# A change to a kernel

A Trainium2 kernel in Tile for eight cores. Each change is traced through the code before it is run; then its result is given, and at the end why.

## The reference

~~~python
import jax, jax.numpy as jnp
from jax import lax
import numpy as np
D_MODEL = 2048
BATCH = 1
SEQ = 512
DEPTH = 1
CHUNK = 64
LEFT_CHUNKS = 8
BAND = LEFT_CHUNKS + 1
D_MIX = D_MODEL
D_ATTN = D_MIX // 2
D_CONV = D_MIX - D_ATTN
HEAD_DIM = 64
N_HEADS = D_ATTN // HEAD_DIM
REL_CLIP = 256
N_REL = 2 * REL_CLIP + 1
CONV_WIDTH = 3
D_IN_PROJ = 3 * D_ATTN + 3 * D_CONV
N_GROUPS = 4
EXPERTS_PER_GROUP = 8
N_EXPERTS = N_GROUPS * EXPERTS_PER_GROUP
TOP_K_INNER = 2
D_EXPERT = 512
MOE_BLOCK = 128
EPS = 1e-6
NEG_INF = -1e30
kernel_name = "hymba_chunk_attn_shortconv_hiermoe"
def rmsnorm(x, g):
    xf = x.astype(jnp.float32)
    y = xf * lax.rsqrt(jnp.mean(xf * xf, axis=-1, keepdims=True) + EPS)
    return (y * g.astype(jnp.float32)).astype(x.dtype)
def chunk_attention(q, k, v, rel_bias):
    b, s = q.shape[0], q.shape[1]
    nc = s // CHUNK
    qc = q.reshape(b, nc, CHUNK, N_HEADS, HEAD_DIM)
    pad = ((0, 0), (LEFT_CHUNKS, 0), (0, 0), (0, 0), (0, 0))
    kp = jnp.pad(k.reshape(b, nc, CHUNK, N_HEADS, HEAD_DIM), pad)
    vp = jnp.pad(v.reshape(b, nc, CHUNK, N_HEADS, HEAD_DIM), pad)
    k_band = jnp.concatenate([kp[:, o:o + nc] for o in range(BAND)], axis=2)
    v_band = jnp.concatenate([vp[:, o:o + nc] for o in range(BAND)], axis=2)
    qi = jnp.arange(CHUNK)[:, None]
    kj = jnp.arange(BAND * CHUNK)[None, :]
    dist = LEFT_CHUNKS * CHUNK + qi - kj
    idx = jnp.clip(dist, -REL_CLIP, REL_CLIP) + REL_CLIP
    bias = rel_bias[:, idx].astype(jnp.float32)
    key_chunk = jnp.arange(nc)[:, None] - LEFT_CHUNKS + (jnp.arange(BAND * CHUNK) // CHUNK)[None, :]
    valid = key_chunk >= 0
    scale = HEAD_DIM ** -0.5
    scores = jnp.einsum('bnqhd,bnkhd->bnhqk', qc, k_band).astype(jnp.float32) * scale + bias
    scores = jnp.where(valid[None, :, None, None, :], scores, jnp.float32(NEG_INF))
    p = jax.nn.softmax(scores, axis=-1).astype(v.dtype)
    o = jnp.einsum('bnhqk,bnkhd->bnqhd', p, v_band)
    return o.reshape(b, s, N_HEADS * HEAD_DIM)
def short_conv(bg, cg, u, w):
    z = cg * u
    y = lax.conv_general_dilated(
        z, w[:, None, :], window_strides=(1,), padding=[(CONV_WIDTH - 1, 0)],
        dimension_numbers=('NWC', 'WIO', 'NWC'), feature_group_count=D_CONV)
    return bg * y
def hier_moe(h, w_rg, b_rg, w_re, b_re, w_gate, w_up, w_down):
    bsz, s, d = h.shape
    t = bsz * s
    xt = h.reshape(t, d)
    tok = jnp.arange(t)
    glog = (xt @ w_rg + b_rg).astype(jnp.float32)
    gprob = jax.nn.softmax(glog, axis=-1)
    g_sel = jnp.argmax(glog, axis=-1).astype(jnp.int32)
    p_g = gprob[tok, g_sel]
    elog = (xt @ w_re + b_re).astype(jnp.float32).reshape(t, N_GROUPS, EXPERTS_PER_GROUP)
    elog_g = elog[tok, g_sel]
    top_v, top_i = lax.top_k(elog_g, TOP_K_INNER)
    w_tok = p_g[:, None] * jax.nn.softmax(top_v, axis=-1)
    eid = g_sel[:, None] * EXPERTS_PER_GROUP + top_i.astype(jnp.int32)
    n = t * TOP_K_INNER
    flat_e = eid.reshape(-1)
    flat_w = w_tok.reshape(-1)
    flat_tok = (jnp.arange(n) // TOP_K_INNER).astype(jnp.int32)
    order = jnp.argsort(flat_e, stable=True)
    se, stok, sw = flat_e[order], flat_tok[order], flat_w[order]
    counts = jnp.bincount(flat_e, length=N_EXPERTS).astype(jnp.int32)
    starts = jnp.cumsum(counts) - counts
    pcounts = (counts + MOE_BLOCK - 1) // MOE_BLOCK * MOE_BLOCK
    pends = jnp.cumsum(pcounts)
    pstarts = pends - pcounts
    dest = pstarts[se] + jnp.arange(n, dtype=jnp.int32) - starts[se]
    n_blocks = -(-n // MOE_BLOCK) + N_EXPERTS
    npad = n_blocks * MOE_BLOCK
    buf_tok = jnp.full((npad,), t, dtype=jnp.int32).at[dest].set(stok)
    buf_w = jnp.zeros((npad,), jnp.float32).at[dest].set(sw)
    block_e = jnp.minimum(
        jnp.searchsorted(pends, jnp.arange(n_blocks, dtype=jnp.int32) * MOE_BLOCK, side='right'),
        N_EXPERTS - 1).astype(jnp.int32)
    xpad = jnp.concatenate([xt, jnp.zeros((1, d), xt.dtype)], axis=0)
    xb = xpad[buf_tok].reshape(n_blocks, MOE_BLOCK, d)
    def expert_block(args):
        xblk, e = args
        a = jax.nn.silu(xblk @ w_gate[e]) * (xblk @ w_up[e])
        return a @ w_down[e]
    yb = lax.map(expert_block, (xb, block_e))
    y = yb.reshape(npad, d) * buf_w[:, None].astype(xt.dtype)
    out = jnp.zeros((t + 1, d), xt.dtype).at[buf_tok].add(y)[:t]
    return out.reshape(bsz, s, d)
def setup_float32(seed: int = 0) -> dict:
    key = jax.random.key(0)
    ks = jax.random.split(key, 18)
    f32 = jnp.float32
    nrm = lambda k, shape, sc: (jax.random.normal(k, shape, f32) * sc).astype(f32)
    return {
        "x": nrm(ks[0], (BATCH, SEQ, D_MODEL), 1.0),
        "norm1": 1.0 + nrm(ks[1], (DEPTH, D_MODEL), 0.02),
        "w_in": nrm(ks[2], (DEPTH, D_MODEL, D_IN_PROJ), D_MODEL ** -0.5),
        "rel_bias": nrm(ks[3], (DEPTH, N_HEADS, N_REL), 0.1),
        "conv_w": nrm(ks[4], (DEPTH, CONV_WIDTH, D_CONV), CONV_WIDTH ** -0.5),
        "g_out_attn": 1.0 + nrm(ks[5], (DEPTH, D_ATTN), 0.02),
        "g_out_conv": 1.0 + nrm(ks[6], (DEPTH, D_CONV), 0.02),
        "w_out": nrm(ks[7], (DEPTH, D_MIX, D_MODEL), D_MIX ** -0.5),
        "norm2": 1.0 + nrm(ks[8], (DEPTH, D_MODEL), 0.02),
        "w_router_group": nrm(ks[9], (DEPTH, D_MODEL, N_GROUPS), D_MODEL ** -0.5),
        "b_router_group": nrm(ks[10], (DEPTH, N_GROUPS), 0.01),
        "w_router_expert": nrm(ks[11], (DEPTH, D_MODEL, N_EXPERTS), D_MODEL ** -0.5),
        "b_router_expert": nrm(ks[12], (DEPTH, N_EXPERTS), 0.01),
        "w_gate": nrm(ks[13], (DEPTH, N_EXPERTS, D_MODEL, D_EXPERT), D_MODEL ** -0.5),
        "w_up": nrm(ks[14], (DEPTH, N_EXPERTS, D_MODEL, D_EXPERT), D_MODEL ** -0.5),
        "w_down": nrm(ks[15], (DEPTH, N_EXPERTS, D_EXPERT, D_MODEL), D_EXPERT ** -0.5),
        "norm_final": 1.0 + nrm(ks[16], (D_MODEL,), 0.02),
    }
def reference_float32(x, norm1, w_in, rel_bias, conv_w, g_out_attn, g_out_conv, w_out, norm2,
              w_router_group, b_router_group, w_router_expert, b_router_expert,
              w_gate, w_up, w_down, norm_final):
    b, s, _ = x.shape
    for l in range(DEPTH):
        h = rmsnorm(x, norm1[l])
        proj = h @ w_in[l]
        q, k, v, bg, cg, u = jnp.split(proj, 6, axis=-1)
        q = q.reshape(b, s, N_HEADS, HEAD_DIM)
        k = k.reshape(b, s, N_HEADS, HEAD_DIM)
        v = v.reshape(b, s, N_HEADS, HEAD_DIM)
        a_out = chunk_attention(q, k, v, rel_bias[l])
        c_out = short_conv(bg, cg, u, conv_w[l])
        mix = jnp.concatenate([rmsnorm(a_out, g_out_attn[l]), rmsnorm(c_out, g_out_conv[l])], axis=-1)
        x = x + mix @ w_out[l]
        h2 = rmsnorm(x, norm2[l])
        x = x + hier_moe(h2, w_router_group[l], b_router_group[l], w_router_expert[l],
                         b_router_expert[l], w_gate[l], w_up[l], w_down[l])
    return rmsnorm(x, norm_final)
_drawn_inputs = setup_float32
def setup_float32(seed=0):
    import zlib
    import numpy as np
    out = dict(_drawn_inputs(seed))
    spreads = {}
    factors = {'g_out_attn': 2.93,
     'g_out_conv': 3.88,
     'norm2': 2.875,
     'b_router_group': 6.654,
     'b_router_expert': 7.548,
     'norm_final': 2.907}
    for name, (base, spread) in spreads.items():
        noise = np.random.default_rng([zlib.crc32(name.encode()), seed]).standard_normal(out[name].shape)
        drawn = base * np.exp(spread * noise) if base else spread * noise
        out[name] = __import__('jax').numpy.asarray(drawn.astype(out[name].dtype))
    for name, factor in factors.items():
        out[name] = (out[name] * factor).astype(out[name].dtype)
    return out
def setup_inputs():
    return {k: jnp.asarray(v).astype(jnp.bfloat16) for k, v in setup_float32(0).items()}
def reference(**inputs):
    out = reference_float32(**{k: v.astype(jnp.float32) for k, v in inputs.items()})
    return jax.tree.map(lambda v: v.astype(jnp.bfloat16), out)
~~~

## The kernel

This version passes the check below. Parts that the changes do not touch are left out, as marked.

~~~python
from contextlib import ExitStack
import concourse.bass as bass
from concourse import mybir
from concourse.libnrt import PhysicalAddress, get_dma_mask_from_physical, logical_to_physical_core_id
from concourse.masks import make_identity
AX = ("core_a", "core_b", "hbm")
F32 = mybir.dt.float32
F32R = mybir.dt.float32r
BF = mybir.dt.bfloat16
F16 = mybir.dt.float16
I32 = mybir.dt.int32
U32 = mybir.dt.uint32
ACT = mybir.ActivationFunctionType
ALU = mybir.AluOpType
XL = mybir.AxisListType
P = 128
NJ = 4
KT = 16
D = 2048
CAP = 96
NWIN = (512 - 1) // CAP
EPS = 1e-6
GROUPS = [list(range(8))]
# ... lines 24 to 38 left out
def kernel(tc, ins, outs):
    nc = tc.nc
    pid = nc.partition_id()
    x2d = ins["x"][0]
    out2d = outs[0][0]
    def bcast(cc, out, in_, mode, pattern):
        sem = free_sems.pop(0)
        n = cc.remote_dma_broadcast_einops(out, in_, remote_sem=sem, **{mode: pattern})
        return sem, n, out
    def arrive(cc, *sent):
        for sem, n, out in sent:
            cc.wait_inc(sem, n, acquire=[out])
    def rsq(ap):
        e = mhalf[:, 0:4] if len(ap.shape) == 2 else mhalf[:].rearrange("p (a b) -> p a b", a=2)
        nc.gpsimd.tensor_tensor(out=ap, in0=ap, in1=e, op=ALU.pow)
    relx = nc.dram_tensor("relx", [2, 768], BF)
    h2d = nc.dram_tensor("h2d", [512, D], BF)
    yd = nc.dram_tensor("yd", [8 * 4 * CAP, 256], BF)
    yv = yd[:, :].rearrange("(r e s) c -> r e s c", r=8, e=4)
    es = ExitStack()
    with es:
        es.enter_context(tc.manual_schedule(engines={mybir.EngineType.PE, mybir.EngineType.SP}))
# ... lines 61 to 63 left out
        W = es.enter_context(tc.sbuf_pool(name="W", bufs=1))
        PS = es.enter_context(tc.psum_pool(name="PS", bufs=1))
        def slot(i, shape, dt, name):
            return W.tile(shape, dt, name=name, tag=f"s{i}")
        def bank(tag, shape, dt=F32, name="pb"):
            return PS.tile(shape, dt, name=name, tag=tag, bufs=2 if tag in ("t", "s") else 1)
        early = const.tile([P, 1], F32, name="early")
# ... lines 71 to 75 left out
        rel = work.tile([2, 768], BF, name="rel", bufs=1)
# ... lines 77 to 79 left out
        pvec = work.tile([21, P], BF, name="pvec", bufs=1)
# ... lines 81 to 100 left out
        def alloc_w(kind, e, s):
            d, shape = {"g": (wg, [P, KT, 512]), "u": (wu, [P, KT, 512]), "d": (wd, [P, 4, D])}[kind]
            d[e] = slot(s, shape, BF, f"w{kind}{e}")
            return d[e]
        def after(inst, *others):
            for o in others:
                tc.add_manual_dep(inst.ins, o.ins.name, mybir.DependencyInfo(
                    mybir.DependencyClass.Sync, mybir.DependencyReason.DATA), reason="dma pacing")
        pieces = []
        def load_w(kind, e, s, gate=None, half=None):
            t = {"g": wg, "u": wu, "d": wd}[kind][e] if half == 1 else alloc_w(kind, e, s)
            v = {"g": ins["w_gate"], "u": ins["w_up"], "d": ins["w_down"]}[kind][0, e]
            v = v.rearrange("(k p) f -> p k f", p=P)
            for i in range(8) if half is None else range(4 * half, 4 * half + 4):
                if kind == "d":
                    k, c = i // 2, slice((i % 2) * 1024, (i % 2) * 1024 + 1024)
                    d = nc.sync.dma_start(t[:, k, c], v[:, k, c])
                else:
                    d = nc.sync.dma_start(t[:, 2 * i:2 * i + 2], v[:, 2 * i:2 * i + 2])
                if gate is not None:
                    after(d, gate)
                if len(pieces) >= 4:
                    after(d, pieces[-4])
                pieces.append(d)
# ... lines 125 to 128 left out
        identb = const.tile([P, P], BF, name="identb")
        make_identity(nc, identb[:])
        identf = const.tile([P, P], F32, name="identf")
        make_identity(nc, identf[:])
        identr = const.tile([P, P], F32R, name="identr")
        nc.vector.tensor_copy(identr[:], identf[:])
        onesf = const.tile([P, P], F32, name="onesf")
        nc.vector.memset(onesf[:], 1.0)
        onesr = const.tile([P, P], F32R, name="onesr")
        nc.vector.tensor_copy(onesr[:], onesf[:])
        onesb = const.tile([P, P], BF, name="onesb")
        nc.vector.memset(onesb[:], 1.0)
        mhalf = const.tile([P, 8], F32, name="mhalf")
        nc.vector.memset(mhalf[:], -0.5)
        mixT = mid.tile([P, 2, 512], F32R, name="mixT")
        stat = mid.tile([P, 2, NJ], F32, name="stat")
        stA = mid.tile([P, 2, 8, NJ], F32, name="stA")
# ... lines 146 to 150 left out
        pcol = const.tile([P, 21], F32, name="pcol")
        nc.vector.tensor_copy(pcol[:], pv_ps[:])
        g1 = pcol[:, 0:16]
        cw = pcol[:, 16:19]
        gac = pcol[:, 19:21]
        def warm(n):
            wps = bank("s", [P, P], F32, "wps")
            for _ in range(n):
                nc.tensor.matmul(wps[:], lhsT=identb[:], rhs=identb[:], start=True, stop=True)
        xh = slot(1, [P, KT, 512], BF, "xh")
        xl = slot(2, [P, KT, 512], BF, "xl")
        def xpose(k):
            tp = bank("t", [P, 512], BF, "tp")
            for j in range(NJ):
                nc.tensor.transpose(tp[:, j * P:(j + 1) * P], xs[:, j, k * P:(k + 1) * P], identb[:])
            nc.scalar.activation(xh[:, k], tp[:], ACT.Copy, scale=g1[:, k:k + 1])
            nc.vector.scalar_tensor_tensor(out=xl[:, k], in0=tp[:], scalar=g1[:, k:k + 1],
                                           in1=xh[:, k], op0=ALU.mult, op1=ALU.subtract)
        def inproj(dst, w, s, k, cols=slice(0, 512)):
            nc.tensor.matmul(dst, lhsT=w[:, k, s], rhs=xh[:, k, cols], start=(k == 0), stop=False)
            nc.tensor.matmul(dst, lhsT=w[:, k, s], rhs=xl[:, k, cols], start=False, stop=(k == KT - 1))
        ss = work.tile([P, NJ, 4], F32, name="ss", bufs=1)
        junk = scr[:, 2048:3072].bitcast(BF)
        def square(n):
            q, j = n // 4, n % 4
            qs = slice(512 * q, 512 * q + 512)
            nc.scalar.activation(junk[:, qs], xs[:, j, qs], ACT.Square, accum_out=ss[:, j, q:q + 1])
        acts = ExitStack()
        acts.enter_context(tc.manual_schedule(engines={mybir.EngineType.Activation}))
# ... lines 180 to 193 left out
        rx = work.tile([P, NJ], F32, name="rx", bufs=1)
# ... lines 195 to 197 left out
        for s in range(3):
            for k in range(KT - 4, KT):
                inproj(pqkv[s][:], wiA, s, k)
            if s == 0:
                rb = work.tile([P, 512], F32, name="rb", bufs=1)
                dgs = work.tile([P, NJ, P], F32, name="dgs", bufs=1, tag="B")
# ... lines 204 to 216 left out
        rev32 = work.tile([P, P], F32, name="rev32", bufs=1, tag="A")
# ... lines 218 to 220 left out
        rev = work.tile([P, P], F32R, name="rev", bufs=1)
# ... lines 222 to 224 left out
        kT = work.tile([P, 512], F32R, name="kT", bufs=1)
# ... lines 226 to 230 left out
        vT = work.tile([P, 512], F32R, name="vT", bufs=1, tag="A")
# ... lines 232 to 234 left out
        todo = [(pc, 1, k) for k in range(KT)] + [(pu, 2, k) for k in range(KT)]
        def fill(n):
            for _ in range(n):
                if todo:
                    d, s, k = todo.pop(0)
                    inproj(d[:], wiB, s, k)
        av = work.tile([P, NJ, P], F32R, name="av", bufs=1, tag="C")
        st = {}
        def scores(n):
# ... lines 244 to 250 left out
            nm = work.tile([P, 1], F32, name="nm")
            nc.vector.tensor_reduce(out=nm[:], in_=sp[:, :w], axis=XL.X, op=ALU.max, negate=True)
            pe = work.tile([P, 512], F32R, name="pe")
            sm = work.tile([P, 1], F32, name="sm")
            nc.scalar.activation(pe[:, :w], sp[:, :w], ACT.Exp, bias=nm[:], scale=1.0, accum_out=sm[:])
            rs = work.tile([P, 1], F32, name="rs")
            nc.vector.reciprocal(rs[:], sm[:])
            st[n] = (pe, rs)
        def ptrans(n):
            i = n // 2
            pe, rs = st[n]
            tps = bank("t", [P, 512], F32R, "tps")
            for kk in range(i + 1):
                nc.tensor.transpose(tps[:, kk * P:(kk + 1) * P], pe[:, kk * P:(kk + 1) * P], identr[:])
            pT = work.tile([P, 512], F32R, name="pT")
            nc.vector.tensor_copy(pT[:, :(i + 1) * P], tps[:, :(i + 1) * P])
            st[n] = (pT, rs)
        def attnv(n):
            i, h = n // 2, n % 2
            pT, rs = st.pop(n)
            ov = bank("m", [P, 64], F32, "ov")
            for kk in range(i + 1):
                nc.tensor.matmul(ov[:], lhsT=pT[:, kk * P:(kk + 1) * P],
                                 rhs=vt[:, kk * P + 64 * h:kk * P + 64 * h + 64],
                                 start=(kk == 0), stop=(kk == i))
            nc.vector.tensor_scalar(out=av[:, i, 64 * h:64 * h + 64], in0=ov[:], scalar1=rs[:],
                                    scalar2=None, op0=ALU.mult)
        scores(0)
        vps = bank("t", [P, 512], F32R, "vps")
        vt = work.tile([P, 512], F32R, name="vt", bufs=1)
# ... lines 281 to 297 left out
        sqa = work.tile([P, 512], F32R, name="sqa", bufs=1, tag="B")
# ... lines 299 to 303 left out
        xsl = mid.tile([P, NJ, 256], BF, name="xsl")
# ... lines 305 to 307 left out
        g2b = const.tile([P, 256], BF, name="g2b")
        nc.sync.dma_start(g2b[:], ins["norm2"][0:1, :].to_broadcast([P, 256]))
        gfb = const.tile([P, 256], BF, name="gfb")
        nc.sync.dma_start(gfb[:], ins["norm_final"][:].unsqueeze(0).to_broadcast([P, 256]))
        rbias = const.tile([P, 36], BF, name="rbias")
        nc.sync.dma_start(rbias[:, 0:4], ins["b_router_group"][0:1, :].to_broadcast([P, 4]))
        nc.sync.dma_start(rbias[:, 4:36], ins["b_router_expert"][0:1, :].to_broadcast([P, 32]))
        wrb = const.tile([P, 2, 36], BF, name="wrb")
        nc.sync.dma_start(wrb[:, :, 0:4], ins["w_router_group"][0].rearrange("(k p) e -> p k e", p=P))
        nc.sync.dma_start(wrb[:, :, 4:36], ins["w_router_expert"][0].rearrange("(k p) e -> p k e", p=P))
        wr = const.tile([P, 2, 36], F32, name="wr")
        nc.gpsimd.tensor_copy(wr[:], wrb[:])
        tri = const.tile([P, P], BF, name="tri")
# ... lines 321 to 323 left out
        iotaC = const.tile([P, CAP], F16, name="iotaC")
        nc.gpsimd.iota(iotaC[:], pattern=[[1, CAP]], base=1, channel_multiplier=0,
                       allow_small_or_imprecise_dtypes=True)
        iotaE = const.tile([P, 32], F32, name="iotaE")
        nc.gpsimd.iota(iotaE[:], pattern=[[CAP, 32]], base=-1, channel_multiplier=0,
                       allow_small_or_imprecise_dtypes=True)
        iotaW = const.tile([1, NWIN], F32, name="iotaW")
        nc.gpsimd.iota(iotaW[:], pattern=[[CAP, NWIN]], base=CAP, channel_multiplier=0,
                       allow_small_or_imprecise_dtypes=True)
        iotaP = const.tile([P, 1], F32, name="iotaP")
        nc.gpsimd.iota(iotaP[:], pattern=[[0, 1]], base=0, channel_multiplier=1,
                       allow_small_or_imprecise_dtypes=True)
        lall = mid.tile([P, 8, NJ * 36], F32, name="lall")
        ssA = mid.tile([P, 8, NJ], F32, name="ssA")
        coll = ExitStack()
        cc = coll.enter_context(tc.collective(
            replica_groups=GROUPS, sems=13,
            shared_outs=[mixA[:], mixC[:], stA[:], lall[:], ssA[:], h2d[:, :], yd[:, :]]))
        free_sems = list(cc.sems)
        sent_a = bcast(cc, mixA[:], mixT[:, 0], "repeat", "R p f -> S p R f")
        zp = work.tile([P, 514], F32, name="zp", bufs=1)
        nc.gpsimd.memset(zp[:, 0:2], 0.0)
        t1 = work.tile([P, 512], F32, name="t1", bufs=1, tag="A")
        nc.vector.tensor_tensor(out=t1[:], in0=pc[:], in1=rb2, op=ALU.mult)
        nc.vector.tensor_tensor(out=zp[:, 2:514], in0=t1[:], in1=pu[:], op=ALU.mult)
        y0 = work.tile([P, 512], F32, name="y0", bufs=1, tag="C")
# ... lines 350 to 355 left out
        co = work.tile([P, 512], F32, name="co", bufs=1, tag="B")
        sqc = work.tile([P, 512], F32R, name="sqc", bufs=1)
        pb = [bank("pp2", [P, 256], F32, "pb0"), bank("s", [P, 256], F32, "pb1")]
        for k in range(KT):
            inproj(pb[0][:], wiB, 0, k, slice(0, 256))
        def sumsq(a, sq):
            sps = bank("m", [P, NJ], F32, "sps")
            for j in range(NJ):
                nc.tensor.matmul(sps[:, j:j + 1], lhsT=sq[:, j * P:(j + 1) * P], rhs=onesr[:, 0:1], start=True, stop=True)
            nc.vector.tensor_copy(stat[:, a], sps[:])
            return bcast(cc, stA[:, a], stat[:, a], "repeat", "R p f -> S p R f")
# ... lines 367 to 377 left out
        rac = mid.tile([P, 2, NJ], F32, name="rac")
        po = [bank("t", [P, 2, 256], F32, "po0"), bank("t", [P, 2, 256], F32, "po1"),
              bank("pp0", [P, 2, 256], F32, "po2"), bank("pp1", [P, 2, 256], F32, "po3")]
        def outproj(a, m, j):
            for r in range(8):
                nc.tensor.matmul(po[j][:, a], lhsT=m[:, r, j * P:(j + 1) * P], rhs=wo[:, 8 * a + r],
                                 start=(r == 0), stop=(r == 7))
        def stats(a):
            nc.vector.tensor_reduce(out=rac[:, a], in_=stA[:, a].rearrange("p r j -> p j r"), axis=XL.X, op=ALU.add)
            got = nc.vector.tensor_scalar(out=rac[:, a], in0=rac[:, a], scalar1=1.0 / 1024, scalar2=EPS,
                                          op0=ALU.mult, op1=ALU.add)
            rsq(rac[:, a])
            return got
# ... lines 391 to 398 left out
        p1.close()
        mid2 = es.enter_context(tc.sbuf_pool(name="mid2", reuse_waits="tile", bufs=1))
        x1 = mid2.tile([P, NJ, 256], F32, name="x1")
        rx2 = mid2.tile([P, NJ], F32, name="rx2")
        wgt = mid2.tile([P, 2, NJ], F32, name="wgt")
        yidx = mid2.tile([P, 2, NJ], I32, name="yidx")
        posm = mid2.tile([P, NJ, 32], F32, name="posm")
        wden = mid2.tile([P, NJ, 32], F32, name="wden")
        wsel = mid2.tile([P, NJ, 32], F32, name="wsel")
        tokc = mid2.tile([P, NJ, 3], BF, name="tokc")
# ... lines 409 to 414 left out
        with ExitStack() as p2:
            s2 = p2.enter_context(tc.sbuf_pool(name="s2", reuse_waits="tile", bufs=1))
            x1g = s2.tile([P, NJ, 256], F32, name="x1g")
            hb = s2.tile([P, NJ, 256], BF, name="hb")
            lst = s2.tile([P, NJ, 36], F32, name="lst")
            sst = s2.tile([P, NJ], F32, name="sst")
            jk = s2.tile([P, 256], F32, name="jk")
            xt2 = s2.tile([P, NJ, 2, P], F32, name="xt2")
            lps = bank("pp2", [P, NJ, 36], F32, "lps")
            def logits(j):
                tq = bank("s", [P, 2, P], F32, "tq")
                for c in range(2):
                    nc.tensor.transpose(tq[:, c], x1g[:, j, c * P:(c + 1) * P], identf[:])
                nc.vector.tensor_copy(xt2[:, j], tq[:])
            def logits2(j):
                for c in range(2):
                    nc.tensor.matmul(lps[:, j], lhsT=xt2[:, j, c], rhs=wr[:, c], start=(c == 0), stop=(c == 1))
# ... lines 432 to 463 left out
            L = s2.tile([P, NJ, 36], F32, name="L")
# ... lines 465 to 474 left out
            gm = s2.tile([P, NJ], F32, name="gm")
            nc.vector.tensor_reduce(out=gm[:], in_=L[:, :, 0:4], axis=XL.X, op=ALU.max)
            gd = mid2.tile([P, NJ, 4], F32, name="gd")
            nc.vector.tensor_tensor(out=gd[:], in0=L[:, :, 0:4], in1=gm[:].unsqueeze(2).to_broadcast([P, NJ, 4]), op=ALU.subtract)
            ng = s2.tile([P, NJ, 4], F32, name="ng")
            nc.vector.tensor_scalar(out=ng[:], in0=gd[:], scalar1=0.0, scalar2=-1e30, op0=ALU.is_lt, op1=ALU.mult)
            em = mid2.tile([P, NJ, 32], F32, name="em")
# ... lines 482 to 484 left out
            t8 = mid2.tile([P, NJ, 8], F32, name="t8")
            for j in range(NJ):
                nc.vector.max(out=t8[:, j], in_=em[:, j])
            M = s2.tile([P, NJ, 32], BF, name="M")
# ... lines 489 to 496 left out
        with ExitStack() as p3:
            b3 = p3.enter_context(tc.sbuf_pool(name="b3", reuse_waits="tile", bufs=1))
            s3 = p3.enter_context(tc.sbuf_pool(name="s3", reuse_waits="tile", bufs=2))
            pose = b3.tile([P, NJ, 4], F16, name="pose")
            nc.vector.tensor_copy(pose[:], posm[:, :, bass.ds(pid * 4, 4)])
            ips = bank("m", [CAP, 4, 3], F32, "ips")
            isb = b3.tile([CAP, 4, 3], F32, name="isb")
            tidx = b3.tile([CAP, 4], I32, name="tidx")
            xT = b3.tile([P, KT, 4, CAP], BF, name="xT")
            aT = b3.tile([P, 4, 4, CAP], BF, name="aT")
            def gather(e, ips):
                sel = s3.tile([P, NJ, CAP], BF, name="sel", bufs=2)
                nc.vector.tensor_tensor(out=sel[:], in0=iotaC[:].unsqueeze(1).to_broadcast([P, NJ, CAP]),
                                        in1=pose[:, :, e:e + 1].to_broadcast([P, NJ, CAP]), op=ALU.is_equal)
                for j in range(NJ):
                    nc.tensor.matmul(ips[:, e], lhsT=sel[:, j], rhs=tokc[:, j], start=(j == 0), stop=(j == NJ - 1))
                warm(10)
                nc.vector.tensor_copy(isb[:, e], ips[:, e])
                nc.vector.tensor_tensor(out=tidx[:, e:e + 1], in0=ips[:, e, 1:2], in1=isb[:, e, 0:1], op=ALU.add)
                xg = s3.tile([CAP, D], BF, name="xg", bufs=2)
                nc.gpsimd.indirect_dma_start(
                    out=xg[:], out_offset=None, in_=h2d[:, :],
                    in_offset=bass.IndirectOffsetOnAxis(ap=tidx[:, e:e + 1], axis=0))
                dgr = s3.tile([CAP, CAP], BF, name="dgr", bufs=4)
                nc.vector.tensor_scalar(out=dgr[:], in0=identb[0:CAP, 0:CAP], scalar1=isb[:, e, 2:3], scalar2=None, op0=ALU.mult)
                return xg, dgr
            def xpose2(e):
                xg, dgr = rows[e]
                for kq in range(4):
                    xp = bank("t", [P, 4, CAP], F32, "xp")
                    for kk in range(4):
                        k = kq * 4 + kk
                        nc.tensor.matmul(xp[:, kk], lhsT=xg[:, k * P:(k + 1) * P], rhs=dgr[:], start=True, stop=True)
                    if kq % 2 == 0:
                        nc.scalar.copy(xT[:, kq * 4:kq * 4 + 4, e], xp[:])
                    else:
                        nc.vector.tensor_copy(xT[:, kq * 4:kq * 4 + 4, e], xp[:])
            rows = [gather(e, ips) for e in range(4)]
            oh = s3.tile([P, 2, NJ, 32], F32, name="oh", bufs=1)
            tmp = s3.tile([P, NJ, 32], F32, name="tmp", bufs=1)
            sm4 = s3.tile([P, 6, NJ, 4], F32, name="sm4", bufs=1)
# ... lines 538 to 552 left out
            inr = s3.tile([P, NJ, 32], F32, name="inr", bufs=1)
# ... lines 554 to 565 left out
            def windows():
                mx = s3.tile([P, 4], F32, name="mx", bufs=1)
# ... lines 568 to 571 left out
                nwf = s3.tile([1, 5], F32, name="nwf", bufs=1)
                cnt = s3.tile([1, 4, NWIN + 1], F32, name="cnt", bufs=1)
# ... lines 574 to 578 left out
                nwi = mid2.tile([1, 5], I32, name="nwi")
# ... lines 580 to 582 left out
            def combiner(r, e, S):
                sw = s3.tile([P, NJ, CAP], BF, name="sw", bufs=1)
                for j in range(NJ):
                    nc.vector.tensor_scalar(out=sw[:, j], in0=iotaC[:], scalar1=posm[:, j, 4 * r + e:4 * r + e + 1],
                                            scalar2=wden[:, j, 4 * r + e:4 * r + e + 1], op0=ALU.is_equal, op1=ALU.mult)
                swp = bank("m", [CAP, 512], BF, "swp")
                for j in range(NJ):
                    nc.tensor.transpose(swp[:, j * P:(j + 1) * P], sw[:, j], identb[:])
                nc.scalar.copy(S[0:CAP, r], swp[:])
            def expert(e, g, u, d, first):
                nonlocal S3, S3y
                gp = bank("pp0", [P, 4, CAP], F32, "gp")
                up = [bank("pp1", [P, 2, CAP], F32, "up0"), bank("pp2", [P, 2, CAP], F32, "up1")]
                sg = s3.tile([P, 4, CAP], F32, name="sg", bufs=1)
                for c in range(4):
                    for k in range(KT):
                        nc.tensor.matmul(gp[:, c], lhsT=g[:, k, c * P:(c + 1) * P], rhs=xT[:, k, e],
                                         start=(k == 0), stop=(k == KT - 1))
                nc.scalar.activation(sg[:], gp[:], ACT.Silu)
                if first and e >= 2:
                    if S3 is None:
                        S3y = slot(1, [P, 2, 8, 512], BF, "S3y")
                        S3 = S3y[:, 0]
                    combiner(4 * e - 8, 3, S3)
                for h in range(2):
                    for c in range(2):
                        for k in range(KT):
                            nc.tensor.matmul(up[h][:, c], lhsT=u[:, k, (2 * h + c) * P:(2 * h + c + 1) * P],
                                             rhs=xT[:, k, e], start=(k == 0), stop=(k == KT - 1))
                    if first and e >= 2:
                        combiner(4 * e - 7 + h, 3, S3)
                    nc.vector.tensor_tensor(out=aT[:, e, 2 * h:2 * h + 2], in0=sg[:, 2 * h:2 * h + 2], in1=up[h][:], op=ALU.mult)
                if first and e == 0:
                    load_w("u", 3, 5)
                    load_w("d", 3, 6)
                if first and e < 3:
                    xpose2(e + 1)
                if first and e >= 2:
                    combiner(4 * e - 5, 3, S3)
                yb = s3.tile([CAP, D], BF, name="yb", bufs=1)
                for n in range(4):
                    yp = bank("s", [CAP, 512], F32, "yp")
                    for c in range(4):
                        nc.tensor.matmul(yp[:], lhsT=aT[:, e, c], rhs=d[:, c, n * 512:(n + 1) * 512],
                                         start=(c == 0), stop=(c == 3))
                    if n % 2 == 0:
                        nc.scalar.copy(yb[:, n * 512:(n + 1) * 512], yp[:])
                    else:
                        nc.vector.tensor_copy(yb[:, n * 512:(n + 1) * 512], yp[:])
                return yb
            def scatter(S, y, j):
                cp = bank(("pp0", "pp1", "pp2", "m")[j], [P, 256], F32, "cp")
                for r in range(8):
                    nc.tensor.matmul(cp[:], lhsT=S[0:CAP, r, j * P:(j + 1) * P], rhs=y[0:CAP, r],
                                     start=(r == 0), stop=(r == 7))
                nc.vector.tensor_tensor(out=x1[:, j], in0=cp[:], in1=x1[:, j], op=ALU.add)
            xpose2(0)
            for e in range(4):
# ... lines 641 to 647 left out
                if e == 2:
                    coll.close()
                    y3 = slot(2, [P, 8, 256], BF, "y3")
                    coll3 = tc.collective(replica_groups=GROUPS, sems=1, shared_outs=[y3[:]])
                    cc = coll3.__enter__()
                    free_sems = list(cc.sems)
                    for j in range(NJ):
                        for i in range(2):
# ... lines 656 to 659 left out
                            nc.vector.scalar_tensor_tensor(out=x1[:, j], in0=yg, scalar=wgt[:, i, j:j + 1],
                                                           in1=x1[:, j], op0=ALU.mult, op1=ALU.add)
            sent_y = bcast(cc, y3[0:CAP], yb[:].rearrange("s (b c) -> s b c", b=8), "rearrange", "R s S c -> S s R c")
            arrive(cc, sent_y)
            coll3.__exit__(None, None, None)
            nw = nc.values_load(nwi[0:1, 0:1], min_val=0, max_val=NWIN)
            with tc.If(nw > 0):
                wf = [slot(0, [P, KT, 512], BF, "wgf"), slot(3, [P, KT, 512], BF, "wuf"), slot(4, [P, 4, D], BF, "wdf")]
                Sf = slot(5, [P, 8, 512], BF, "Sf")
                yf = slot(8, [P, 8, 256], BF, "yf")
                for e in range(4):
                    ne = nc.values_load(nwi[0:1, e + 1:e + 2], min_val=0, max_val=NWIN)
                    with tc.For_i(0, ne):
                        pe = posm[:].rearrange("p j (r e) -> p j r e", e=4)[:, :, :, e]
                        nc.vector.tensor_scalar(out=pe, in0=pe, scalar1=-float(CAP), scalar2=None, op0=ALU.add)
                        nc.vector.tensor_scalar(out=pose[:, :, e], in0=pose[:, :, e], scalar1=-float(CAP), scalar2=None, op0=ALU.add)
                        for t, w, q in ((wf[0], "w_gate", "(k p) f -> p k f"), (wf[1], "w_up", "(k p) f -> p k f"),
                                        (wf[2], "w_down", "(k p) f -> p k f")):
                            nc.sync.dma_start(t[:], ins[w][0, e].rearrange(q, p=P))
                        rows[e] = gather(e, bank("m", [CAP, 4, 3], F32, "ipf"))
                        xpose2(e)
                        yb = expert(e, wf[0], wf[1], wf[2], False)
                        for r in range(8):
                            combiner(r, e, Sf)
                        with tc.collective(replica_groups=GROUPS, sems=1, shared_outs=[yf[:]]) as cc:
                            free_sems = list(cc.sems)
                            sent_y = bcast(cc, yf[0:CAP], yb[:].rearrange("s (b c) -> s b c", b=8), "rearrange", "R s S c -> S s R c")
                            arrive(cc, sent_y)
                        for j in range(NJ):
                            scatter(Sf, yf, j)
        finA = slot(7, [P, 3, 8, 258], BF, "finA")
        finB = slot(9, [P, 8, 258], BF, "finB")
        fin = [finA[:, 0], finA[:, 1], finA[:, 2], finB[:]]
        with ExitStack() as p4:
            b4 = p4.enter_context(tc.sbuf_pool(name="b4", reuse_waits="tile", bufs=1))
            s4 = p4.enter_context(tc.sbuf_pool(name="s4", reuse_waits="tile", bufs=2))
            xf = b4.tile([P, NJ, 258], BF, name="xf")
            jk2 = b4.tile([P, 256], F32, name="jk2")
            rf = b4.tile([P, NJ], F32, name="rf")
            sf = b4.tile([P, NJ], F32, name="sf")
            nc.gpsimd.memset(finA[:], 0.0)
            nc.gpsimd.memset(finB[:], 0.0)
            cc = p4.enter_context(tc.collective(replica_groups=GROUPS, sems=4, shared_outs=[finA[:], finB[:]]))
            free_sems = list(cc.sems)
            p4.enter_context(tc.manual_schedule(engines={mybir.EngineType.DVE}))
            for j in range(NJ):
                scatter(S3, y3, j)
                nc.scalar.activation(jk2[:], x1[:, j], ACT.Square, accum_out=sf[:, j:j + 1])
                nc.vector.tensor_tensor(out=xf[:, j, 0:256], in0=x1[:, j], in1=gfb[:], op=ALU.mult)
                nc.vector.tensor_copy(xf[:, j, 256:257], sf[:, j:j + 1])
                nc.vector.tensor_tensor(out=xf[:, j, 257:258], in0=sf[:, j:j + 1], in1=xf[:, j, 256:257], op=ALU.subtract)
            for arm in tc.SwitchCoreId([mybir.EngineType.Pool], n=256):
                rank = arm.logical % 8
                base = arm.logical - rank
                to = PhysicalAddress.from_phys(logical_to_physical_core_id(base, arm.node_id_4))
                for j in range(NJ):
                    cc.remote_dma(fin[j][:, rank], xf[:, j], remote_sem=free_sems[j], pid=to.pnc, routing_id=to.rid,
                                  dma_engine_mask=get_dma_mask_from_physical(arm.pa.phys, to.phys))
                if rank == 0:
                    total = sum(bin(get_dma_mask_from_physical(
                        logical_to_physical_core_id(base + r, arm.node_id_4), to.phys)).count("1") for r in range(8))
                    for j in range(NJ):
                        cc.wait_inc(free_sems[j], total, acquire=[fin[j]])
            for j in range(NJ):
                nc.vector.tensor_reduce(out=rf[:, j:j + 1], in_=fin[j][:, :, 256:258], axis=XL.XY, op=ALU.add)
# ... lines 725 to 727 left out
                fo = s4.tile([P, 8, 256], BF, name="fo", bufs=4)
                nc.vector.tensor_scalar(out=fo[:], in0=fin[j][:, :, 0:256], scalar1=rf[:, j:j + 1], scalar2=None, op0=ALU.mult)
                nc.sync.dma_start(out2d[j * P:(j + 1) * P, :], fo[:].rearrange("p r c -> p (r c)"))
~~~

## The check

Each version is built for the chip and then run in the instruction-level simulator with its race detector on. The run must end, and the outputs must be finite and agree with the reference within bounds. A version can fail by a data race, a semaphore race, a deadlock, NaN or inf, wrong values, a read of memory that it has not written, or a refusal by the build. The simulator fills memory that was never written with NaN and refuses most reads of bytes that still belong to an earlier tile. Tile gives a tile its slot at its first write; tiles of one tag take their slots in the order in which the code first writes them, while other ready work may be reordered; a deadlock over slots is found when the kernel is built.

## Change 1, to the kernel above

~~~diff
--- before.py
+++ after.py
@@ -520,8 +520,8 @@
                 dgr = s3.tile([CAP, CAP], BF, name="dgr", bufs=4)
                 nc.vector.tensor_scalar(out=dgr[:], in0=identb[0:CAP, 0:CAP], scalar1=isb[:, e, 2:3], scalar2=None, op0=ALU.mult)
                 return xg, dgr
-            def xpose2(e):
-                xg, dgr = rows[e]
+            def xpose2(e, src=None):
+                xg, dgr = src or rows[e]
                 for kq in range(4):
                     xp = bank("t", [P, 4, CAP], F32, "xp")
                     for kk in range(4):
@@ -580,10 +580,10 @@
                 nc.vector.tensor_copy(nwi[:], nwf[:])
                 return nwi
             S3, S3y = None, None
-            def combiner(r, e, S):
+            def combiner(r, e, S, pos):
                 sw = s3.tile([P, NJ, CAP], BF, name="sw", bufs=1)
                 for j in range(NJ):
-                    nc.vector.tensor_scalar(out=sw[:, j], in0=iotaC[:], scalar1=posm[:, j, 4 * r + e:4 * r + e + 1],
+                    nc.vector.tensor_scalar(out=sw[:, j], in0=iotaC[:], scalar1=pos[:, j, 4 * r + e:4 * r + e + 1],
                                             scalar2=wden[:, j, 4 * r + e:4 * r + e + 1], op0=ALU.is_equal, op1=ALU.mult)
                 swp = bank("m", [CAP, 512], BF, "swp")
                 for j in range(NJ):
@@ -603,14 +603,14 @@
                     if S3 is None:
                         S3y = slot(1, [P, 2, 8, 512], BF, "S3y")
                         S3 = S3y[:, 0]
-                    combiner(4 * e - 8, 3, S3)
+                    combiner(4 * e - 8, 3, S3, posm)
                 for h in range(2):
                     for c in range(2):
                         for k in range(KT):
                             nc.tensor.matmul(up[h][:, c], lhsT=u[:, k, (2 * h + c) * P:(2 * h + c + 1) * P],
                                              rhs=xT[:, k, e], start=(k == 0), stop=(k == KT - 1))
                     if first and e >= 2:
-                        combiner(4 * e - 7 + h, 3, S3)
+                        combiner(4 * e - 7 + h, 3, S3, posm)
                     nc.vector.tensor_tensor(out=aT[:, e, 2 * h:2 * h + 2], in0=sg[:, 2 * h:2 * h + 2], in1=up[h][:], op=ALU.mult)
                 if first and e == 0:
                     load_w("u", 3, 5)
@@ -618,24 +618,52 @@
                 if first and e < 3:
                     xpose2(e + 1)
                 if first and e >= 2:
-                    combiner(4 * e - 5, 3, S3)
+                    combiner(4 * e - 5, 3, S3, posm)
                 yb = s3.tile([CAP, D], BF, name="yb", bufs=1)
                 for n in range(4):
                     yp = bank("s", [CAP, 512], F32, "yp")
                     for c in range(4):
-                        nc.tensor.matmul(yp[:], lhsT=aT[:, e, c], rhs=d[:, c, n * 512:(n + 1) * 512],
-                                         start=(c == 0), stop=(c == 3))
+                        if first and e == 3:
+                            rhs = d[:, c].rearrange("p (b t c) -> p t b c", b=8, t=2)[:, n // 2, 4 * (n % 2):4 * (n % 2) + 4]
+                        else:
+                            rhs = d[:, c, n * 512:(n + 1) * 512]
+                        nc.tensor.matmul(yp[:], lhsT=aT[:, e, c], rhs=rhs, start=(c == 0), stop=(c == 3))
                     if n % 2 == 0:
                         nc.scalar.copy(yb[:, n * 512:(n + 1) * 512], yp[:])
                     else:
                         nc.vector.tensor_copy(yb[:, n * 512:(n + 1) * 512], yp[:])
                 return yb
-            def scatter(S, y, j):
-                cp = bank(("pp0", "pp1", "pp2", "m")[j], [P, 256], F32, "cp")
-                for r in range(8):
-                    nc.tensor.matmul(cp[:], lhsT=S[0:CAP, r, j * P:(j + 1) * P], rhs=y[0:CAP, r],
-                                     start=(r == 0), stop=(r == 7))
-                nc.vector.tensor_tensor(out=x1[:, j], in0=cp[:], in1=x1[:, j], op=ALU.add)
+            def overflow():
+                nw = nc.values_load(nwi[0:1, 0:1], min_val=0, max_val=NWIN)
+                with tc.If(nw > 0, preferred_fallthrough_block=False):
+                    wf = [slot(0, [P, KT, 512], BF, "wgf"), slot(3, [P, KT, 512], BF, "wuf"), slot(4, [P, 4, D], BF, "wdf")]
+                    Sy = slot(9, [P, 8, 768], BF, "Sy")
+                    Sf, yf = Sy[:, :, 0:512], Sy[:, :, 512:768]
+                    posw = s3.tile([P, NJ, 32], F32, name="posw", bufs=1)
+                    nc.vector.tensor_copy(posw[:], posm[:])
+                    for e in range(4):
+                        ne = nc.values_load(nwi[0:1, e + 1:e + 2], min_val=0, max_val=NWIN)
+                        with tc.For_i(0, ne):
+                            pe = posw[:].rearrange("p j (r e) -> p j r e", e=4)[:, :, :, e]
+                            nc.vector.tensor_scalar(out=pe, in0=pe, scalar1=-float(CAP), scalar2=None, op0=ALU.add)
+                            nc.vector.tensor_scalar(out=pose[:, :, e], in0=pose[:, :, e], scalar1=-float(CAP), scalar2=None, op0=ALU.add)
+                            for t, w in ((wf[0], "w_gate"), (wf[1], "w_up"), (wf[2], "w_down")):
+                                nc.sync.dma_start(t[:], ins[w][0, e].rearrange("(k p) f -> p k f", p=P))
+                            xpose2(0, gather(e, bank("m", [CAP, 4, 3], F32, "ipf")))
+                            yb = expert(0, wf[0], wf[1], wf[2], False)
+                            for r in range(8):
+                                combiner(r, e, Sf, posw)
+                            with tc.collective(replica_groups=GROUPS, sems=1, shared_outs=[yf]) as cw:
+                                (sw,) = cw.sems
+                                n = cw.remote_dma_broadcast_einops(yf[0:CAP], yb[:].rearrange("s (b c) -> s b c", b=8), remote_sem=sw,
+                                                                   rearrange="R s S c -> S s R c")
+                                cw.wait_inc(sw, n, acquire=[yf[0:CAP]])
+                            for j in range(NJ):
+                                cp = bank(("pp0", "pp1", "pp2", "m")[j], [P, 256], F32, "cp")
+                                for r in range(8):
+                                    nc.tensor.matmul(cp[:], lhsT=Sf[0:CAP, r, j * P:(j + 1) * P], rhs=yf[0:CAP, r],
+                                                     start=(r == 0), stop=(r == 7))
+                                nc.vector.tensor_tensor(out=x1[:, j], in0=cp[:], in1=x1[:, j], op=ALU.add)
             xpose2(0)
             for e in range(4):
                 yb = expert(e, wg[e], wu[e], wd[e], True)
@@ -645,10 +673,17 @@
                     sent_y = bcast(cc, yv[:, e].rearrange("r s c -> s r c"), yb[:].rearrange("s (b c) -> s b c", b=8),
                                    "rearrange", "R s S c -> S s R c")
                     arrive(cc, sent_y)
+                if e == 1:
+                    finA = slot(7, [P, 3, 8, 258], BF, "finA")
+                    y3B = slot(2, [P, 4112], BF, "y3B")
+                    y3 = y3B[:, 0:2048].rearrange("p (t r c) -> p t r c", t=2, r=8)
+                    fin = [finA[:, 0], finA[:, 1], finA[:, 2], y3B[:, 2048:4112].rearrange("p (r c) -> p r c", r=8)]
+                    nc.gpsimd.memset(finA[:].bitcast(F32), 0.0)
+                    nc.gpsimd.memset(y3B[:, 2048:4112].bitcast(F32), 0.0)
                 if e == 2:
                     coll.close()
-                    y3 = slot(2, [P, 8, 256], BF, "y3")
-                    coll3 = tc.collective(replica_groups=GROUPS, sems=1, shared_outs=[y3[:]])
+                    overflow()
+                    coll3 = tc.collective(replica_groups=GROUPS, sems=2 + NJ, shared_outs=[y3B[:], finA[:]])
                     cc = coll3.__enter__()
                     free_sems = list(cc.sems)
                     for j in range(NJ):
@@ -657,74 +692,47 @@
                             nc.gpsimd.indirect_dma_start(
                                 out=yg, out_offset=None, in_=yd[:, :],
                                 in_offset=bass.IndirectOffsetOnAxis(ap=yidx[:, i, j:j + 1], axis=0))
-                            nc.vector.scalar_tensor_tensor(out=x1[:, j], in0=yg, scalar=wgt[:, i, j:j + 1],
-                                                           in1=x1[:, j], op0=ALU.mult, op1=ALU.add)
-            sent_y = bcast(cc, y3[0:CAP], yb[:].rearrange("s (b c) -> s b c", b=8), "rearrange", "R s S c -> S s R c")
-            arrive(cc, sent_y)
-            coll3.__exit__(None, None, None)
-            nw = nc.values_load(nwi[0:1, 0:1], min_val=0, max_val=NWIN)
-            with tc.If(nw > 0):
-                wf = [slot(0, [P, KT, 512], BF, "wgf"), slot(3, [P, KT, 512], BF, "wuf"), slot(4, [P, 4, D], BF, "wdf")]
-                Sf = slot(5, [P, 8, 512], BF, "Sf")
-                yf = slot(8, [P, 8, 256], BF, "yf")
-                for e in range(4):
-                    ne = nc.values_load(nwi[0:1, e + 1:e + 2], min_val=0, max_val=NWIN)
-                    with tc.For_i(0, ne):
-                        pe = posm[:].rearrange("p j (r e) -> p j r e", e=4)[:, :, :, e]
-                        nc.vector.tensor_scalar(out=pe, in0=pe, scalar1=-float(CAP), scalar2=None, op0=ALU.add)
-                        nc.vector.tensor_scalar(out=pose[:, :, e], in0=pose[:, :, e], scalar1=-float(CAP), scalar2=None, op0=ALU.add)
-                        for t, w, q in ((wf[0], "w_gate", "(k p) f -> p k f"), (wf[1], "w_up", "(k p) f -> p k f"),
-                                        (wf[2], "w_down", "(k p) f -> p k f")):
-                            nc.sync.dma_start(t[:], ins[w][0, e].rearrange(q, p=P))
-                        rows[e] = gather(e, bank("m", [CAP, 4, 3], F32, "ipf"))
-                        xpose2(e)
-                        yb = expert(e, wf[0], wf[1], wf[2], False)
-                        for r in range(8):
-                            combiner(r, e, Sf)
-                        with tc.collective(replica_groups=GROUPS, sems=1, shared_outs=[yf[:]]) as cc:
-                            free_sems = list(cc.sems)
-                            sent_y = bcast(cc, yf[0:CAP], yb[:].rearrange("s (b c) -> s b c", b=8), "rearrange", "R s S c -> S s R c")
-                            arrive(cc, sent_y)
-                        for j in range(NJ):
-                            scatter(Sf, yf, j)
-        finA = slot(7, [P, 3, 8, 258], BF, "finA")
-        finB = slot(9, [P, 8, 258], BF, "finB")
-        fin = [finA[:, 0], finA[:, 1], finA[:, 2], finB[:]]
+            sent_y = [bcast(cc, y3[0:CAP, t], yb[:, t * 1024:(t + 1) * 1024].rearrange("s (b c) -> s b c", b=8),
+                            "rearrange", "R s S c -> S s R c") for t in range(2)]
+            arrive(cc, *sent_y)
+            for j in range(NJ):
+                for i in range(2):
+                    nc.vector.scalar_tensor_tensor(out=x1[:, j], in0=S3y[:, 1, 2 * j + i, 0:256], scalar=wgt[:, i, j:j + 1],
+                                                   in1=x1[:, j], op0=ALU.mult, op1=ALU.add)
+            cps = [bank(t, [P, 256], F32, "cp") for t in ("pp0", "pp1", "pp2", "m")]
+            for t in range(2):
+                for j in range(NJ):
+                    for r in range(8):
+                        nc.tensor.matmul(cps[j][:, t * P:(t + 1) * P], lhsT=S3[0:CAP, r, j * P:(j + 1) * P], rhs=y3[0:CAP, t, r],
+                                         start=(r == 0), stop=(r == 7))
         with ExitStack() as p4:
             b4 = p4.enter_context(tc.sbuf_pool(name="b4", reuse_waits="tile", bufs=1))
             s4 = p4.enter_context(tc.sbuf_pool(name="s4", reuse_waits="tile", bufs=2))
             xf = b4.tile([P, NJ, 258], BF, name="xf")
             jk2 = b4.tile([P, 256], F32, name="jk2")
             rf = b4.tile([P, NJ], F32, name="rf")
-            sf = b4.tile([P, NJ], F32, name="sf")
-            nc.gpsimd.memset(finA[:], 0.0)
-            nc.gpsimd.memset(finB[:], 0.0)
-            cc = p4.enter_context(tc.collective(replica_groups=GROUPS, sems=4, shared_outs=[finA[:], finB[:]]))
-            free_sems = list(cc.sems)
             p4.enter_context(tc.manual_schedule(engines={mybir.EngineType.DVE}))
             for j in range(NJ):
-                scatter(S3, y3, j)
-                nc.scalar.activation(jk2[:], x1[:, j], ACT.Square, accum_out=sf[:, j:j + 1])
+                nc.vector.tensor_tensor(out=x1[:, j], in0=cps[j][:], in1=x1[:, j], op=ALU.add)
+                nc.scalar.activation(jk2[:], x1[:, j], ACT.Square, accum_out=xf[:, j, 256:258].bitcast(F32))
                 nc.vector.tensor_tensor(out=xf[:, j, 0:256], in0=x1[:, j], in1=gfb[:], op=ALU.mult)
-                nc.vector.tensor_copy(xf[:, j, 256:257], sf[:, j:j + 1])
-                nc.vector.tensor_tensor(out=xf[:, j, 257:258], in0=sf[:, j:j + 1], in1=xf[:, j, 256:257], op=ALU.subtract)
-            for arm in tc.SwitchCoreId([mybir.EngineType.Pool], n=256):
-                rank = arm.logical % 8
-                base = arm.logical - rank
-                to = PhysicalAddress.from_phys(logical_to_physical_core_id(base, arm.node_id_4))
-                for j in range(NJ):
-                    cc.remote_dma(fin[j][:, rank], xf[:, j], remote_sem=free_sems[j], pid=to.pnc, routing_id=to.rid,
+                for arm in tc.SwitchCoreId([mybir.EngineType.Pool], n=256):
+                    rank = arm.logical % 8
+                    base = arm.logical - rank
+                    to = PhysicalAddress.from_phys(logical_to_physical_core_id(base, arm.node_id_4))
+                    cc.remote_dma(fin[j][:, rank].bitcast(F32), xf[:, j].bitcast(F32), remote_sem=free_sems[j], pid=to.pnc, routing_id=to.rid,
                                   dma_engine_mask=get_dma_mask_from_physical(arm.pa.phys, to.phys))
-                if rank == 0:
-                    total = sum(bin(get_dma_mask_from_physical(
-                        logical_to_physical_core_id(base + r, arm.node_id_4), to.phys)).count("1") for r in range(8))
-                    for j in range(NJ):
+                    if rank == 0:
+                        total = sum(bin(get_dma_mask_from_physical(
+                            logical_to_physical_core_id(base + r, arm.node_id_4), to.phys)).count("1") for r in range(8))
                         cc.wait_inc(free_sems[j], total, acquire=[fin[j]])
             for j in range(NJ):
-                nc.vector.tensor_reduce(out=rf[:, j:j + 1], in_=fin[j][:, :, 256:258], axis=XL.XY, op=ALU.add)
+                nc.vector.tensor_reduce(out=rf[:, j:j + 1], in_=fin[j][:, :, 256:258].bitcast(F32), axis=XL.XY, op=ALU.add)
                 nc.vector.tensor_scalar(out=rf[:, j:j + 1], in0=rf[:, j:j + 1], scalar1=1.0 / D, scalar2=EPS,
                                         op0=ALU.mult, op1=ALU.add)
                 nc.gpsimd.tensor_tensor(out=rf[:, j:j + 1], in0=rf[:, j:j + 1], in1=mhalf[:, 0:1], op=ALU.pow)
                 fo = s4.tile([P, 8, 256], BF, name="fo", bufs=4)
-                nc.vector.tensor_scalar(out=fo[:], in0=fin[j][:, :, 0:256], scalar1=rf[:, j:j + 1], scalar2=None, op0=ALU.mult)
+                nc.vector.tensor_scalar(out=fo[:, 0:6], in0=fin[j][:, 0:6, 0:256], scalar1=rf[:, j:j + 1], scalar2=None, op0=ALU.mult)
+                nc.scalar.activation(fo[:, 6:8], fin[j][:, 6:8, 0:256], ACT.Copy, scale=rf[:, j:j + 1])
                 nc.sync.dma_start(out2d[j * P:(j + 1) * P, :], fo[:].rearrange("p r c -> p (r c)"))
+            coll3.__exit__(None, None, None)
~~~

### Trace

1. Hunks in order.
- `xpose2(e, src=None)`: takes an explicit (xg, dgr) pair.
- `combiner(..., pos)`: reads `pos` in place of `posm`; the call sites in `expert` pass `posm`.
- `expert`: a permuted `rhs` view of `d` when `first and e == 3`; bank "s".
- `scatter` is removed and `overflow()` added: slots 0, 3, 4, 9, new tile `posw`, a collective `cw` with one semaphore.
- At `e == 1`: `finA` in slot 7 and `y3B` in slot 2, with two Pool memsets.
- At `e == 2`: `overflow()` is called, then `coll3` opens with `sems=2 + NJ`.
- After the loop: y3 travels in two halves, the yg adds move there, and `cps` takes pp0, pp1, pp2 and m.
- p4: the sum of squares sits as fp32 inside `xf`; there is one switch per j; `fo` is split over two engines; `coll3` exits last.

2. Column permutation. The view "p (b t c) -> p t b c" with b=8, t=2 gives c=128. For n=0 the slice is t=0, b=0..3; n=1 is t=0, b=4..7; n=2 is t=1, b=0..3; n=3 is t=1, b=4..7. Each is [128, 4, 128], 512 columns, one bank of output. `yb[:, t*1024 + b*128 + c]` therefore holds column b*256 + t*128 + c. The send takes `yb[:, t*1024:(t+1)*1024]` as (b c) with b=8, so destination b gets its own 128 columns of half t. At the receiver, `y3[0:CAP, t, r]` is [96, 128] and goes to `cps[j][:, t*P:(t+1)*P]`, which is columns t*128..t*128+127 of that core's 256. The mapping is consistent. Is a three-dimensional moving operand against a two-dimensional output legal? The element counts agree at 512, and the later dims are element steps along the partition, which the Trainium skill's SBUF page allows. What the builder says of the differing rank is not visible.

3. PSUM groups in `cps`. For each j, t=0 runs r=0..7, start at 0 and stop at 7; t=1 then opens a second group in the same bank. The Trainium skill's PSUM page says that a starting matmul clears the written bits of the whole bank but not the data. Group t=0 is complete by then, so its 128 columns keep their sums. The other j are in other banks. The four tags with one buffer each hold gp, up0, up1 and swp of expert 3 before, all consumed inside `expert`. Each `cps` tile is read once, by `in0=cps[j][:]`. Values hold.

4. Semaphores of `coll3`. The count is 2+4 = 6. Two `bcast` calls pop two, leaving `free_sems[0..3]`, one per j. Each is waited once on rank 0 with `total` summed over eight senders. `overflow()` takes its own `cw.sems` and leaves `free_sems` alone. It is called after `coll.close()` and before `coll3` enters, so the collectives do not nest. No two increments meet one wait.

5. Can the switch inside the j loop lock up? Rank 0 on Pool sends `xf[0]`, waits for eight arrivals in `fin[0]`, then takes j=1. Ranks 1..7 only send. Their `xf[j]` comes from VectorE and ScalarE and of the arrivals in `coll3` needs only y3, already arrived by `arrive(cc, *sent_y)`. Rank 0's VectorE runs all four j before the first `tensor_reduce` in its fixed order, so Pool gets `xf[1..3]` without waiting for a reduce. Each Pool `pow` comes after the switch of its own j by data. No cycle.

6. Who fills `fin` before it is read? `finA` and `y3B[:, 2048:4112]` are memset at `e == 1`; remote writes can come only after `coll3` opens with both as `shared_outs`. Rank 0 acquires `fin[j]`; the others read zeros and compute 0 × (EPS)^-0.5, finite. The y3 part spans elements 0..2047 and fin[3] 2048..4111, 2064 = 8×258, so they are disjoint. Rows 96..127 of y3 are never read: the matmuls take `0:CAP`.

7. Bitcasts. `xf[:, j, 256:258]` starts at byte j*516 + 512, a multiple of 4, and becomes [128, 1] fp32. `fin[j][:, :, 256:258]` has row step 258 elements, 129 words; partition steps 6192 and 4112 are even too. `xf[:, j]` as fp32 is 129 words and matches `fin[j][:, rank]`. The sender's fp32 bits go over as bytes, and the final scale reads only 0:256 as bf16. VectorE writes 0:256 and ScalarE writes 256:258, so they share no byte. Removing the hi/lo split loses no precision.

8. Overflow against expert 3. At `e == 2` expert 3 still needs `xT[:, :, 3]` (written by `xpose2(e + 1)`), its weights, `posm` and S3. The loop uses `xT[:, k, 0]` and `aT[:, 0]` through `expert(0, ...)`, both finished. `posw` is a copy, so `posm` stays intact for combiners r=4..7. `pose`, `isb` and `tidx` are altered, but all four first gathers are past them and `rows[3]` was consumed in `expert(2)`. `Sf` and `yf` split 768 into 512 + 256. Slots 5 and 6 hold u3 and d3, and the overflow no longer touches 5. `x1` gets the overflow adds before the yg adds; addition order is harmless in fp32.

9. Slots 7 and 2 at `e == 1`, and 0, 3, 4, 9 at `e == 2`: are earlier tenants done? The weight and mix tile assignments are in left-out lines. `finA` is 12384 bytes and `y3B` 8224. Slot 2 holds `xl` at 16384 bytes. `Sy` takes 12288 bytes; slot 9's printed tenant was finB at 4128, so its size is not settled. Nothing printed contradicts the choice, and leaving 5 and 8 free agrees with weights of expert 3 living there.

10. `nwi` must exist at `e == 2`; the call of `windows()` is left out. The yg targets are also left out, but S3y's second half has no other user, and the moved add reads `S3y[:, 1, 2*j+i, 0:256]`.

11. Lifetimes after p3. `coll3` stays open while p3's pools close; `coll` likewise stayed open across `p1.close()`. New p4 tiles wait by tile for the users of their own bytes, and the sends of `yb` are recorded accesses. `fo` is written in 0:6 by VectorE and 6:8 by ScalarE and read once by the DMA; the Copy with a [128, 1] scale is a legal ACTIVATE operand.

12. Weighing. Layout, semaphore counts, groups and byte offsets close. The riskiest new access is the early memset of `finA` and `y3B` in slots 7 and 2, ordered against remote writes by `shared_outs=[y3B[:], finA[:]]`; earlier tenancy stays unseen, and a late tenant could mean a slot deadlock. The forecast is a pass.

Verdict before the run: it passes the check (chance of passing: 75 in 100).

### Result

The version passed the check.

## Why change 1 passed

A near version produced NaN or inf:

~~~text
concourse.bass_interp.WorkerFailure: Worker process crashed during simulation: 1 (exit code 1), 2 (exit code 1), 3 (exit code 1), 4 (exit code 1), 5 (exit code 1), 6 (exit code 1), 7 (exit code 1), 8 (exit code 1)
Worker 1 raised bass_rust.NonfiniteError: xf_3834 has 1 nan elements, 0.0030281007751937986%
(The other workers' errors are in this exception's `raised`, and on stderr.)
~~~

From that version to this one:

~~~diff
--- before.py
+++ after.py
@@ -636,5 +636,5 @@
             def overflow():
                 nw = nc.values_load(nwi[0:1, 0:1], min_val=0, max_val=NWIN)
-                with tc.If(nw > 0):
+                with tc.If(nw > 0, preferred_fallthrough_block=False):
                     wf = [slot(0, [P, KT, 512], BF, "wgf"), slot(3, [P, KT, 512], BF, "wuf"), slot(4, [P, 4, D], BF, "wdf")]
                     Sy = slot(9, [P, 8, 768], BF, "Sy")
@@ -693,9 +693,11 @@
                                 out=yg, out_offset=None, in_=yd[:, :],
                                 in_offset=bass.IndirectOffsetOnAxis(ap=yidx[:, i, j:j + 1], axis=0))
-                            nc.vector.scalar_tensor_tensor(out=x1[:, j], in0=yg, scalar=wgt[:, i, j:j + 1],
-                                                           in1=x1[:, j], op0=ALU.mult, op1=ALU.add)
             sent_y = [bcast(cc, y3[0:CAP, t], yb[:, t * 1024:(t + 1) * 1024].rearrange("s (b c) -> s b c", b=8),
                             "rearrange", "R s S c -> S s R c") for t in range(2)]
             arrive(cc, *sent_y)
+            for j in range(NJ):
+                for i in range(2):
+                    nc.vector.scalar_tensor_tensor(out=x1[:, j], in0=S3y[:, 1, 2 * j + i, 0:256], scalar=wgt[:, i, j:j + 1],
+                                                   in1=x1[:, j], op0=ALU.mult, op1=ALU.add)
             cps = [bank(t, [P, 256], F32, "cp") for t in ("pp0", "pp1", "pp2", "m")]
             for t in range(2):
@@ -719,5 +721,5 @@
                     base = arm.logical - rank
                     to = PhysicalAddress.from_phys(logical_to_physical_core_id(base, arm.node_id_4))
-                    cc.remote_dma(fin[j][:, rank], xf[:, j], remote_sem=free_sems[j], pid=to.pnc, routing_id=to.rid,
+                    cc.remote_dma(fin[j][:, rank].bitcast(F32), xf[:, j].bitcast(F32), remote_sem=free_sems[j], pid=to.pnc, routing_id=to.rid,
                                   dma_engine_mask=get_dma_mask_from_physical(arm.pa.phys, to.phys))
                     if rank == 0:
~~~

The most fragile place is `accum_out=xf[:, j, 256:258].bitcast(F32)`. The last two bf16 slots of each row now hold one fp32 sum of squares. The lower half of an fp32 word is arbitrary mantissa bits, and read as bf16 it can have an all-ones exponent with a nonzero mantissa, which is a NaN pattern.

The near version sent `fin[j][:, rank], xf[:, j]` without a view, so the transfer read these halves as bf16. Its message reports 1 nan element in `xf_3834`, 0.0030281%. That is 1 of 128 × 258 = 33024, one whole `xf[:, j]` counted in bf16. The message names the tensor but not the instruction; the send is the only instruction in the printed code that reads `xf`, and it reads one whole `xf[:, j]`. The other two differences do not explain the message: a NaN in `x1` would be found at a read of `x1`, before the send, and the message names `xf`.

The passing version sends `fin[j][:, rank].bitcast(F32), xf[:, j].bitcast(F32)`. Row and partition offsets fall on 4-byte boundaries, so each row is 129 words and the last word is the finite sum. The other readers agree: `tensor_reduce` bitcasts 256:258, and both `fo` writers read only 0:256. The rule, that a read is checked for finiteness in the dtype of its access pattern, comes from the message. A plain copy moves the same bytes under either view; no run of the near version on a chip is shown.

The trace in hindsight. The forecast was right. Step 7 decided it: it followed the bitcasts through sum, send and reduce and counted 129 words, but never asked what the halves look like as bf16, which is the risk the near version met.

Step 5 is false in "waits for eight arrivals in `fin[0]`, then takes j=1": `cc.wait_inc` there executes nothing and holds no engine; later accesses to `fin[j]` on that core wait. The same holds for its "already arrived by `arrive(cc, *sent_y)`": that call only declares the counts, and the later reads of `y3` wait for them. Its finding of no cycle stands.

Step 4 is false as written in "No two increments meet one wait": the increments of eight senders meet the one count declared on each `free_sems[j]`. What holds is that each semaphore serves one transfer per sender and one declared count.

Step 9 guessed at earlier slot tenants, and that slot 8 serves expert 3; step 10 rested on left-out lines for `windows()` and the yg targets. The pass settles that the build found no slot deadlock and that no unwritten read occurred.

To carry over. When two bf16 slots are made to carry one fp32 value, check that every access covering them, copies and remote sends included, views them as fp32; a bf16 view can show the checker a NaN in the low half.
